# A change to a kernel

A Trainium2 kernel in raw Bass. Each change is traced through the code before it is run; then its result is given, and at the end why.

## The inputs

From the reference program:

~~~python
D_MODEL = 1024
BATCH = 1
SEQ = 256
DEPTH = 2
N_A_LAYERS = DEPTH // 2
N_B_LAYERS = DEPTH - N_A_LAYERS
EPS = 1e-6
PLE_DIM = 256
D_FF = ((8 * D_MODEL // 3 + 255) // 256) * 256
A_KEY_DIM = 128
A_HEADS = D_MODEL // A_KEY_DIM
A_VAL_DIM = D_MODEL // A_HEADS
A_WIDTH = A_HEADS * A_KEY_DIM
A_CHUNK = 64
B_HEADS = 16
B_NOPE = 128
B_ROPE = 64
B_VDIM = 128
B_Q_LORA = 512
B_KV_LORA = 256
Q_BLOCK = 128
ROPE_THETA = 10000.0
CHUNK = 64
NORM_EPS = 1e-6
SB_HEADS = 8
SB_HEAD_DIM = 64
SB_WIDTH = SB_HEADS * SB_HEAD_DIM
POOL_WINDOWS = (2, 4, 8, 16)
POOL_GROUPS = len(POOL_WINDOWS)
POOL_WIDTH = D_MODEL - SB_WIDTH
POOL_GROUP_DIM = POOL_WIDTH // POOL_GROUPS
EVEN_IN_WIDTH = 3 * SB_WIDTH + POOL_WIDTH
EVEN_MIX_WIDTH = SB_WIDTH + POOL_WIDTH
GLA_HEADS = 4
GLA_KEY_WIDTH = D_MODEL // 2
GLA_VALUE_WIDTH = D_MODEL
GLA_KEY_DIM = GLA_KEY_WIDTH // GLA_HEADS
GLA_VALUE_DIM = GLA_VALUE_WIDTH // GLA_HEADS
GLA_GATE_RANK = 16
GLA_TAU = 16.0
FFN_HIDDEN = 2816
CONV_WIDTH = 3
def setup_inputs(seed=0):
    out = dict(first_inputs(seed))
    for name, value in second_inputs(seed + 1).items():
        if name != "x":
            out[name + "_2"] = value
    return out
def setup_inputs(seed=0):
    import zlib
    import numpy as np
    out = dict(_drawn_inputs(seed))
    spreads = {}
    factors = {'a_out_gain': 3.8,
     'kv_norm_in': 8.0,
     'kv_latent_norm': 8.0,
     'b_q_norm': 8.0,
     'mix_norm_even_2': 3.008,
     'sb_q_gain_2': 8.0,
     'sb_k_gain_2': 8.0,
     'mix_norm_odd_2': 3.156,
     'gla_b_a_2': 8.0,
     'gla_o_gain_2': 6.632,
     'ffn_norm_2': 2.941,
     'ffn_conv_b_2': 5.959}
    for name, (base, spread) in spreads.items():
        noise = np.random.default_rng([zlib.crc32(name.encode()), seed]).standard_normal(out[name].shape)
        drawn = base * np.exp(spread * noise) if base else spread * noise
        out[name] = __import__('jax').numpy.asarray(drawn.astype(out[name].dtype))
    for name, factor in factors.items():
        out[name] = (out[name] * factor).astype(out[name].dtype)
    return out
~~~

## The kernel

This version passes the check below. Parts that the changes do not touch are left out, as marked.

~~~python
import numpy as np
from contextlib import ExitStack
import concourse.bass as bass
from concourse import mybir
F32 = mybir.dt.float32
F32R = mybir.dt.float32r
I32 = mybir.dt.int32
ALU = mybir.AluOpType
ACT = mybir.ActivationFunctionType
AX = mybir.AxisListType
P = 128
SEQ = 256
# ... lines 13 to 18 left out
A_HEADS = 8
# ... lines 20 to 23 left out
GLA_HEADS = 4
# ... lines 25 to 55 left out
    def mixer(name, n, proj, out, first, loop, last, opening=None):
# ... lines 57 to 131 left out
for _name, _cols in (("mean1024", P), ("freq", 1), ("mean256", P), ("mean512", P), ("mean128", P), ("mean64", P), ("ident", P),
                     ("rotate", P), ("later", P), ("ones", P), ("restart", SEQ), ("visible", 3 * P),
# ... lines 134 to 138 left out
def build(nc, weights, xT, pT, positions, params, pool_w, w_a2, consts, level_mask, out, phases=PHASES):
# ... lines 140 to 154 left out
    with ExitStack() as ctx:
# ... lines 156 to 181 left out
        h_val = sb("h_val", [P, 2, SEQ])
# ... lines 183 to 202 left out
        wk = ctx.enter_context(nc.psum_tensor("wk", [P, 4, 512], F32))
# ... lines 204 to 207 left out
        def const(name, a=0, b=None):
            c0, n = CONSTS[name]
            return cst[:, c0 + a:c0 + (n if b is None else b)]
        def param(name, col=0, n=1):
            c0 = PARAMS[name][0]
            if type(col) is int:
                return par[:, c0 + col:c0 + col + n]
            return par[:, bass.ds(col + c0, n)]
        def over_tokens(ap, n):
            return ap.unsqueeze(1).to_broadcast([P, n, SEQ])
# ... lines 218 to 249 left out
        def use_tiles(pe, seg, i, first, handlers, signal=None, at_tile=None, wide=1):
            n_real = len(seg.tiles(0))
            for n, handler in enumerate(handlers):
                k, at = divmod(first + n * wide, seg.T)
                slot, turn = stream_at(seg, i, k)
                if at == 0:
                    pe.wait_ge(S(f"lo_ready{slot}"), turn + 1)
                assert at + wide <= seg.T
                cols = slice(at * P, (at + wide) * P)
                last = handler(w_hi[slot][:, cols], w_lo[slot][:, cols])
                at += wide - 1
                t = k * seg.T + at
                if at == seg.T - 1 or t == n_real - 1:
                    last.then_inc(S("unit_used"), 1)
                elif t == at_tile:
                    last.then_inc(S(signal), 1)
        def channel_tile(dst, a_hi, a_lo, start=False, stop=True):
            def go(hi, lo):
                nc.tensor.matmul(dst, hi, a_hi, start=start, stop=False, skip_group_check=True)
                nc.tensor.matmul(dst, hi, a_lo, start=False, stop=False, skip_group_check=True)
                return nc.tensor.matmul(dst, lo, a_hi, start=False, stop=stop, skip_group_check=True)
            return go
        def token_tile(dst_of, a_hi, a_lo, start=False):
            def go(hi, lo):
                for b in range(TB):
                    tok = slice(b * P, b * P + P)
                    nc.tensor.matmul(dst_of(b), a_hi[:, tok], hi, start=start and b == 0, stop=False, skip_group_check=True)
                    nc.tensor.matmul(dst_of(b), a_hi[:, tok], lo, start=False, stop=False, skip_group_check=True)
# ... lines 278 to 280 left out
        def out_tiles(n_k):
            return [channel_tile(acc[:, n // 2, n % 2 * SEQ:n % 2 * SEQ + SEQ], h_hi[:, k, :], h_lo[:, k, :])
                    for k in range(n_k) for n in range(KD)]
        def last_outputs(pe, seg, n_k):
            hs = out_tiles(n_k)
# ... lines 286 to 313 left out
        def scale_of(name, k):
            gain, col = NORM_OF[name]
            return both_gains[:, k:k + 1] if behind_final(name) else param(gain, col + k)
        def act_x(act, name, k):
            x_ready(act, name, k // 2 + 1)
            act_free_xhi(act, name)
            nc.scalar.activation(x_of(name)[0][:, k, :], x[:, k, :], ACT.Copy, scale=scale_of(name, k)).then_inc(S("xg_hi"), 1)
        def dve_x(v, name, k):
            v.wait_ge(S("xg_hi"), xg_base[name] + k + 1)
            hi, lo = x_of(name)
            nc.vector.scalar_tensor_tensor(lo[:, k, :], x[:, k, :], scale_of(name, k), hi[:, k, :].bitcast(F32),
# ... lines 325 to 372 left out
        def act_rstd_behind_final(act, name):
# ... lines 374 to 378 left out
            nc.scalar.activation(fin_r1_sq, fin_ln, ACT.Exp, scale=-1.0).then_inc(S("final_r1"), 1)
            nc.scalar.activation(fin_r1, fin_ln, ACT.Exp, scale=-0.5).then_inc(S("final_r1"), 1)
# ... lines 381 to 383 left out
            nc.scalar.activation(fin_r2, fin_ln_2, ACT.Exp, scale=-0.5).then_inc(S("final_r2"), 1)
# ... lines 385 to 391 left out
        def dve_final(v):
            for k in range(KD):
                nc.vector.scalar_tensor_tensor(x[:, k, :], x[:, k, :], param("final_norm", k), fin_r1[:, 0:SEQ],
# ... lines 395 to 399 left out
        def act_squares(act, name):
# ... lines 401 to 403 left out
            elif behind_final(name):
                need(act, "sumsq", nn - 1)
                for k in range(KD):
                    last = nc.scalar.activation(tmp[:, k, :], x[:, k, :], ACT.Square, scale=param("final_norm", k))
# ... lines 408 to 411 left out
        def act_rstd(act, name):
# ... lines 413 to 417 left out
            bank = norm_bank(name)
            nc.scalar.activation(ln_ms[:, :], bank[:, 0:SEQ], ACT.Ln, bias=eps[:, :]).then_inc(S("ln_mean"), 1)
            nc.scalar.activation(ln_tok[:, :], bank[:, SEQ:SEQ + 2 * TB], ACT.Ln, bias=eps[:, :]).then_inc(S("ln_mean"), 1)
            act.wait_ge(S("ln_mean"), 2 * nn + 2)
            nc.scalar.activation(rstd[:, :], ln_ms[:, :], ACT.Exp, scale=-0.5).then_inc(S("rstd_ready"), 1)
            nc.scalar.activation(rstd_tok[:, :], ln_tok[:, :], ACT.Exp, scale=-0.5).then_inc(S("rstd_ready"), 1)
# ... lines 424 to 457 left out
        def pe_mean(pe, name):
# ... lines 459 to 461 left out
            total, bank = norm_sum(name)
# ... lines 463 to 465 left out
            nc.tensor.matmul(bank[:, 0:SEQ], const("mean1024"), total, start=True, stop=True, skip_group_check=True)
            for b in range(TB):
                last = nc.tensor.matmul(bank[:, SEQ + 2 * b:SEQ + 2 * b + 2], total[:, b * P:b * P + P], const("mean1024", 0, 2),
# ... lines 469 to 489 left out
        def pe_ffn(pe, name):
# ... lines 491 to 493 left out
            def up(seg, i, j, opening=False):
                for half in range(2):
                    need(pe, "up_read", 2 * (n0 + j) - 1 + half)
                    hs = []
                    for k in range(KD):
                        for n in range(2):
                            bank = wk[:, half + 2 if opening and name in same_norm else half, :]
                            hs.append(channel_tile(bank[:, n * SEQ:n * SEQ + SEQ], xs_hi[:, k, :], xs_lo[:, k, :],
# ... lines 502 to 526 left out
            with pe.Fori(0, NJ - 1) as j:
                up(loop, j, j + 1)
                pe.wait_ge(S("h_lo_ready"), 2 * j + (2 * n0 + 1))
                use_tiles(pe, loop, j, 32, out_tiles(2)[:KD], "half_out_used", 39)
                pe.wait_ge(S("h_lo_ready"), 2 * j + (2 * n0 + 2))
                use_tiles(pe, loop, j, 40, out_tiles(2)[KD:])
            pe.wait_ge(S("h_lo_ready"), 2 * (n0 + NJ) - 1)
            use_tiles(pe, last, 0, 0, out_tiles(2)[:KD])
# ... lines 535 to 540 left out
        def act_ffn(act, name, conv):
# ... lines 542 to 544 left out
            def group(j):
                if conv:
                    for half in range(2):
# ... lines 548 to 550 left out
                        for n in range(2):
                            tile = j * 2 + (22 * half + n)
                            col = (tile + 44 * conv_index[name]) * 4
                            nc.scalar.activation(cv[half][:, n, :], src[:, n, 2:258], ACT.Identity, scale=param("conv", col + 2),
                                                 bias=param("conv", col + 3)).then_inc(S("conv_last"), 1)
# ... lines 556 to 562 left out
            def hidden(j, used, half_used=0):
# ... lines 564 to 568 left out
                nc.scalar.activation(h_hi[:, 0, :], h_val[:, 0, :], ACT.Copy).then_inc(S("h_hi_ready"), 1)
                need(act, "unit_used", used)
                nc.scalar.activation(h_hi[:, 1, :], h_val[:, 1, :], ACT.Copy).then_inc(S("h_hi_ready"), 1)
# ... lines 572 to 592 left out
        def dve_ffn(v, name, conv):
# ... lines 594 to 597 left out
            def group(seg, i, j, ahead=()):
                bank = banks[2:4] if seg is first and name in same_norm else banks[0:2]
# ... lines 600 to 606 left out
                nc.vector.tensor_tensor(ff_gate[:, :, o:o + SEQ], bank[0], over_tokens(rstd[:, :], 2), ALU.mult).then_inc(S("up_read"), 1)
# ... lines 608 to 614 left out
                nc.vector.tensor_tensor(ff_up[:, :, o:o + SEQ], bank[1], over_tokens(rstd[:, :], 2), ALU.mult).then_inc(S("up_read"), 1)
# ... lines 616 to 619 left out
                if conv:
                    for half in range(2):
                        src = (ff_gate, ff_up)[half]
                        for n in range(2):
# ... lines 624 to 627 left out
                            nc.vector.scalar_tensor_tensor(cv[2 + half][:, n, :], src[:, n, 1:257], param("conv", col + 1),
# ... lines 629 to 633 left out
                        for n in range(2):
                            col = (j * 2 + (22 * half + n) + 44 * conv_index[name]) * 4
                            v.wait_ge(S("conv_one"), 4 * (c0 + j) + 2 * half + n + 1)
                            nc.vector.scalar_tensor_tensor(cv[4 + half][:, n, :], src[:, n, 0:256], param("conv", col),
# ... lines 638 to 647 left out
                nc.vector.tensor_tensor(h_val[:, :, :], ff_act, cv[5] if conv else ff_up[:, :, 0:SEQ], ALU.mult).then_inc(S("h_ready"), 1)
                for k in range(2):
                    v.wait_ge(S("h_hi_ready"), 2 * (n0 + j) + (k + 1))
                    nc.vector.tensor_tensor(h_lo[:, k, :], h_val[:, k, :], h_hi[:, k, :].bitcast(F32), ALU.subtract).then_inc(S("h_lo_ready"), 1)
# ... lines 652 to 667 left out
        class Steps:
            def __init__(self, sem, *names):
                self.sem, self.names = sem, names
            def done(self, ins, name):
                assert name in self.names
                ins.then_inc(S(self.sem), 1)
            def after(self, eng, i, name):
                need(eng, self.sem, i * len(self.names) + (self.names.index(name) + 1))
        def scan(out_, decay, add, first=0.0):
            return nc.vector.tensor_tensor_scan(out_, decay, add, first, ALU.mult, ALU.add)
        def mul(out_, a, b):
            return nc.vector.tensor_tensor(out_, a, b, ALU.mult)
# ... lines 680 to 688 left out
        def mixer_segs(name):
            return [segs[f"{name}.{s}"] for s in ("proj0", "proj1", "loop", "out0", "out1")]
        def out_used(name, i):
            _, _, loop, out0, _ = mixer_segs(name)
            if type(i) is int:
                if i == 0:
                    return 0
                if i == loop.n + 1:
                    return out0.unit(0, 1)
# ... lines 698 to 708 left out
            return [h for group in zip(*hs) for h in group]
        def x_tiles(dst, start, tokens=False):
            if tokens:
                return [token_tile(dst, x_hi[:, k, :], x_lo[:, k, :], start and k == 0) for k in range(KD)]
            return [channel_tile(dst, x_hi[:, k, :], x_lo[:, k, :], start and k == 0) for k in range(KD)]
        hg_f, hg_r, hg_q, hg_k, hg_lf, hg_b, hg_ex, hg_qt, hg_kt, hg_st, hg_v, hg_g, hg_sg, hg_sq, hg_ln, hg_rms, hg_n = take(
# ... lines 715 to 721 stand in the diff
        HG_A_OUT_GATE = Steps("hgrn_gate_sigmoid", "sigmoid")
        HG_A_SQUARE = Steps("hgrn_square", "square")
# ... lines 724 to 731 stand in the diff
        def halves(ap, m):
            view = ap.rearrange("p (n h m) -> p n h m", h=2, m=m)
            return view[:, :, 0, :], view[:, :, 1, :]
        def pe_hgrn(pe):
            proj0, _, loop, out0, out1 = mixer_segs("hgrn")
            kt, qt = tiles(hg_kt, 8), tiles(hg_qt, 8)
            def round_(i, rnd):
                for slot, level in enumerate(HG_ROUNDS[rnd]):
                    b, n = divmod(slot, 2)
                    for blk in range(TB):
                        tok = slice(blk * P, blk * P + P)
                        keys, queries = (kt[:, level, tok], qt[:, level, tok]) if level < LEVELS else (hg_k[:, tok], hg_q[:, tok])
                        c = (2 * n + blk) * P
                        last = nc.tensor.matmul(wk[:, 2 + b, c:c + P], keys, queries, start=(n == 0 and blk == 0), stop=True,
                                                skip_group_check=True)
                HG_P_SCORES.done(last, ("round_a", "round_b")[rnd])
            def mean(i):
                HG_A_SQUARE.after(pe, i, "square")
                HG_P_MEAN.done(nc.tensor.matmul(wk[:, 3, 0:SEQ], const("mean128"), hg_sq, start=True, stop=True,
                                                skip_group_check=True), "mean")
            f_q = side_by_side(x_tiles(wk[:, 0, 0:SEQ], True), x_tiles(wk[:, 0, SEQ:512], False))
            def body(i, has_next=True, has_last=True):
                seg = proj_place("hgrn", i + 1)
                if has_next:
                    if has_last:
                        HG_V_GATHER.after(pe, i - 1, "across")
                    else:
                        HG_V_PREP.after(pe, i, "q")
                    use_tiles(pe, *seg, 0, f_q[:8])
                if has_last:
                    mean(i - 1)
                if has_next:
                    use_tiles(pe, *seg, 8, f_q[8:], "hgrn_f_q_done", 15)
                if has_next and not has_last:
                    HG_V_VALUES.after(pe, i, "gate")
# ... lines 767 to 792 stand in the diff
                                             skip_group_check=True), "o")
            token_x = x_tiles(lambda b: wk[:, 1, SEQ + b * P:SEQ + b * P + P], False, tokens=True)
            opening_tiles(pe, "hgrn", (proj0, 0), f_q, 2)
            use_tiles(pe, proj0, 0, 16, x_tiles(wk[:, 1, 0:SEQ], True))
            pe_mean(pe, "hgrn")
            pe_clear_acc(pe, "hgrn")
            use_tiles(pe, proj0, 0, 24, token_x)
            body(0, has_last=False)
            with pe.Fori(0, loop.n) as r:
                body(r + 1)
            body(A_HEADS - 1, has_next=False)
            mean(A_HEADS - 1)
            HG_V_OUT.after(pe, A_HEADS - 1, "lo")
            last_outputs(pe, out1, 1)
        def act_hgrn(act):
            proj0, proj1, loop, out0, out1 = mixer_segs("hgrn")
            def rms(i):
# ... lines 810 to 816 stand in the diff
                HG_A_GATES.done(nc.scalar.activation(hg_r[:, SEQ:512], hg_f, ACT.Sigmoid, scale=-1.0), "minus_f")
            def out_sigmoid(i):
                HG_V_VALUES.after(act, i, "gate")
                HG_V_OUT.after(act, i - 1, "y")
                HG_A_OUT_GATE.done(nc.scalar.activation(hg_sg, hg_g, ACT.Sigmoid), "sigmoid")
            def log_f(i):
                h = bass.ds(i, 1)
                HG_A_GATES.after(act, i, "f")
                HG_A_GATES.done(nc.scalar.activation(hg_lf, hg_r[:, 0:SEQ], ACT.Ln, scale=one_lb[:, h], bias=lb[:, h]), "log_f")
            def decays(i):
                HG_V_PREP.after(act, i, "diff")
                HG_A_GATES.done(nc.scalar.activation(hg_ex, hg_diff, ACT.Exp), "decays")
# ... lines 829 to 831 left out
            def hi(i):
                HG_V_OUT.after(act, i, "y")
                need(act, "unit_used", out_used("hgrn", i))
                HG_A_OUT.done(nc.scalar.activation(h_hi[:, 0, :], h_val[:, 0, :], ACT.Copy), "hi")
            def body(i):
                rms(i - 1)
# ... lines 838 to 849 left out
            HG_A_0.done(nc.scalar.activation(small[:, 16:24], small[:, 32:40], ACT.Exp), "e0")
            HG_A_0.done(nc.scalar.activation(small[:, 24:32], small[:, 40:48], ACT.Exp), "e1")
# ... lines 852 to 869 left out
            rms(A_HEADS - 2)
            out_sigmoid(A_HEADS - 1)
            hi(A_HEADS - 2)
            square(A_HEADS - 1)
            round_next(act, out0, 0, 0)
            rms(A_HEADS - 1)
            hi(A_HEADS - 1)
        def dve_hgrn(v):
# ... lines 878 to 880 left out
            diff_q, diff_k = hg_diff[:, 0:1024], hg_diff[:, 1024:2048]
            def f(i):
                if type(i) is int and i == 0:
                    v.wait_ge(S("mean"), norm_index["hgrn"] + 1)
                else:
                    v.wait_ge(S("hgrn_f_q_done"), i)
# ... lines 887 to 893 stand in the diff
                HG_A_GATES.after(v, i, "log_f")
                HG_V_PREP.done(scan(hg_b, const("restart"), hg_lf), "b")
                HG_V_PREP.after(v, i, "b")
                for level in range(LEVELS):
                    m = 64 >> level
                    lower, upper = halves(hg_b, m)
                    last = lower[:, :, m - 1:m].to_broadcast([P, P // m, m])
                    c = slice(level * P, level * P + P)
                    nc.vector.tensor_tensor(diff_q[:, c].rearrange("p (n m) -> p n m", m=m), upper, last, ALU.subtract)
                    nc.vector.tensor_tensor(diff_k[:, c].rearrange("p (n m) -> p n m", m=m), last, lower, ALU.subtract)
                nc.vector.tensor_copy(diff_q[:, 896:1024], hg_b[:, P:SEQ])
                HG_V_PREP.done(nc.vector.tensor_tensor(diff_k[:, 896:1024], hg_b[:, P - 1:P].to_broadcast([P, P]), hg_b[:, 0:P],
                                                       ALU.subtract), "diff")
            def scaled(i):
                HG_A_GATES.after(v, i, "decays")
                for level in range(LEVELS + 1):
                    m = 64 >> level if level < LEVELS else P
                    q_up, k_low = halves(hg_q, m)[1], halves(hg_k, m)[0]
                    qt_up, kt_low = halves(tiles(hg_qt, 8)[:, level, :], m)[1], halves(tiles(hg_kt, 8)[:, level, :], m)[0]
                    c = slice(level * P, level * P + P)
                    mul(qt_up, q_up, hg_ex[:, c].rearrange("p (n m) -> p n m", m=m))
                    c = slice(1024 + level * P, 1024 + level * P + P)
                    last = mul(kt_low, k_low, hg_ex[:, c].rearrange("p (n m) -> p n m", m=m))
                HG_V_PREP.done(last, "scaled")
            def value_gate(i):
# ... lines 919 to 922 left out
                HG_V_VALUES.done(mul(hg_g, wk[:, 1, 0:SEQ], rstd[:, :]), "gate")
            def gather(i, rnd):
                HG_P_SCORES.after(v, i, ("round_a", "round_b")[rnd])
                for n, level in enumerate(HG_ROUNDS[rnd]):
                    if n:
                        HG_V_GATHER.after(v, i, "ab"[rnd] + str(n - 1))
                    elif rnd:
                        HG_V_GATHER.after(v, i, "a3")
                    nc.vector.tensor_copy(small[:, 63:64], small[:, 62:63])
# ... lines 932 to 954 stand in the diff
                    q(i + 1)
# ... lines 956 to 964 stand in the diff
                    HG_A_OUT_GATE.after(v, i, "sigmoid")
                    value_gate(i + 1)
            HG_A_0.after(v, 0, "e1")
            HG_V_0.done(nc.vector.tensor_tensor(small[:, 48:56], small[:, 16:24], small[:, 24:32], ALU.add), "sum")
            HG_V_0.after(v, 0, "sum")
            HG_V_0.done(nc.vector.reciprocal(small[:, 56:64], small[:, 48:56]), "recip")
            HG_V_0.after(v, 0, "recip")
            HG_V_0.done(mul(lb, small[:, 16:24], small[:, 56:64]), "lb")
# ... lines 973 to 975 left out
            nc.vector.memset(hg_qt, 0.0)
            nc.vector.memset(hg_kt, 0.0)
            HG_V_0.done(nc.vector.memset(hg_st, 0.0), "zeroed")
            HG_V_0.after(v, 0, "zeroed")
            v.wait_ge(S("mask_landed"), 16)
            f(0)
# ... lines 982 to 994 stand in the diff
        def dve_hgrn_bounds(v):
            l0, l1 = param("a_lb_logits", 0, 8), param("a_lb_logits", 8, 8)
            top = small[:, 48:56]
            HG_V_0.done(nc.vector.tensor_tensor(top, l0, l1, ALU.max), "max")
            HG_V_0.after(v, 0, "max")
            HG_V_0.done(nc.vector.tensor_tensor(small[:, 32:40], l0, top, ALU.subtract), "m0")
            HG_V_0.done(nc.vector.tensor_tensor(small[:, 40:48], l1, top, ALU.subtract), "m1")
        pl_gate, pl_sig = take(512, 512)
        PL_V = Steps("ple_gate", "scaled", "mixed", "added")
        PL_A = Steps("ple_sigmoid", "sigmoid")
# ... lines 1005 to 1027 left out
        def act_ple(act, name):
# ... lines 1029 to 1035 left out
            for i in range(4):
                for k in range(2 * i - 2, 2 * i) if i else ():
                    act_x(act, after_ple(name), k)
                PL_V.after(act, 4 * p0 + i, "scaled")
                PL_V.after(act, 4 * p0 + i - 1, "mixed")
                PL_A.done(nc.scalar.activation(pl_sig, pl_gate, ACT.Sigmoid), "sigmoid")
# ... lines 1042 to 1047 left out
        def dve_ple(v, name):
            gate, p0 = segs[name + ".gate"], ple_index[name]
            v.wait_ge(S("rstd_ready"), 2 * norm_index[name] + 2)
            for i in range(4):
# ... lines 1052 to 1054 left out
                PL_A.after(v, 4 * p0 + i - 1, "sigmoid")
                PL_V.done(nc.vector.tensor_tensor(tiles(pl_gate, 2), tiles(acc[:, i, :], 2), over_tokens(rstd[:, :], 2), ALU.mult), "scaled")
                PL_A.after(v, 4 * p0 + i, "sigmoid")
                PL_V.done(mul(acc[:, i, :], pl_sig, wk[:, i, :]), "mixed")
# ... lines 1059 to 1061 left out
        LA_A = Steps("latent_act", "square", "ln", "rms", "hi0", "hi1")
# ... lines 1063 to 1081 left out
        def pe_latent_mean(pe, name):
# ... lines 1083 to 1085 left out
            for k in range(nk):
                last = nc.tensor.matmul(wk[:, 0, 0:SEQ], const(mean), la_sq[:, k * SEQ:k * SEQ + SEQ], start=(k == 0), stop=(k == nk - 1),
                                        skip_group_check=True)
            LA_PE.done(last, "mean")
            if name == "kv":
                pe.wait_ge(S("kr_scaled"), 1)
                nc.tensor.matmul(wk[:, 1, SEQ:512], const("rotate"), kr_in, start=True, stop=True, skip_group_check=True).then_inc(S("kr_rotated"), 1)
# ... lines 1093 to 1095 left out
        def act_latent(act, name):
# ... lines 1097 to 1112 left out
            LA_A.done(nc.scalar.activation(la_rms, la_ln, ACT.Exp, scale=-0.5), "rms")
            for half in range(2):
                LA_V.after(act, li, f"normed{half}")
                k0, k1 = half * nk // 2, (half + 1) * nk // 2
                LA_A.done(nc.scalar.activation(hi[:, k0:k1, :], tiles(la_n[:, k0 * SEQ:k1 * SEQ], nk // 2), ACT.Copy), f"hi{half}")
        def dve_latent(v, name):
            seg, li = segs[name], latent_index[name]
            nk, _, gain, hi, lo = latent_of(name)
# ... lines 1121 to 1125 left out
            LA_V.done(nc.vector.tensor_tensor(lat[:, 0:2, :], tiles(wk[:, 0, :], 2), over_tokens(rstd[:, :], 2), ALU.mult), "first")
            if name == "kv":
                LA_V.done(nc.vector.memset(la_ln, 0.0), "second")
                mul(kr_in, wk[:, 1, 0:SEQ], rstd[:, :]).then_inc(S("kr_scaled"), 1)
                v.wait_ge(S("kr_rotated"), 1)
                v.wait_ge(S("angles_ready"), 2)
                mul(kr_a, kr_in, cos[:, :])
                mul(kr_b, wk[:, 1, SEQ:512], sin[:, :]).then_inc(S("kr_turned"), 1)
# ... lines 1134 to 1137 left out
            LA_A.after(v, li, "rms")
            for half in range(2):
                for k in range(half * nk // 2, (half + 1) * nk // 2):
                    last = nc.vector.scalar_tensor_tensor(la_n[:, k * SEQ:k * SEQ + SEQ], lat[:, k, :], param(gain, k), la_rms, ALU.mult, ALU.mult)
                LA_V.done(last, f"normed{half}")
            for half in range(2):
                LA_A.after(v, li, f"hi{half}")
                k0, k1 = half * nk // 2, (half + 1) * nk // 2
                LA_V.done(nc.vector.tensor_tensor(lo[:, k0:k1, :], tiles(la_n[:, k0 * SEQ:k1 * SEQ], nk // 2),
                                                  hi[:, k0:k1, :].bitcast(F32), ALU.subtract), f"lo{half}")
        def dve_angles(v):
# ... lines 1149 to 1157 left out
            link(nc.vector.tensor_scalar(ang, ang, const("freq"), None, ALU.mult))
# ... lines 1159 to 1179 left out
        ML_V_OUT = Steps("mla_head_out", "o", "lo")
# ... lines 1181 to 1186 left out
        ml_mask = const("score_mask")
# ... lines 1188 to 1193 left out
        def pe_mla(pe):
            proj0, _, loop, out0, out1 = mixer_segs("mla")
# ... lines 1196 to 1215 left out
            def rotate(i):
                ML_V_PROJ.after(pe, i, "qr0")
                ML_P_ROT.done(nc.tensor.matmul(wk[:, 1, SEQ:512], const("rotate"), ml_qr0, start=True, stop=True, skip_group_check=True), "rot")
# ... lines 1219 to 1231 left out
            def transpose(i):
                ML_V_SOFT.after(pe, i, "p")
                for h in range(2):
                    for c in range(3):
                        last = nc.tensor.transpose(wk[:, 2 + h, c * P:c * P + P], ml_p[:, h * 384 + c * P:h * 384 + c * P + P], const("ident"))
# ... lines 1237 to 1245 left out
            def body(i, has_next=True, has_last=True):
                scores(i)
                if has_next:
# ... lines 1249 to 1251 left out
                if has_next:
                    rotate(i + 1)
                if has_last:
                    ML_V_OUT.after(pe, i - 1, "lo")
                    if has_next:
                        use_tiles(pe, loop, i - 1, 20, out_tiles(2))
                    else:
                        use_tiles(pe, out0, 0, 0, out_tiles(2))
# ... lines 1260 to 1263 left out
            body(0, has_last=False)
            with pe.Fori(0, loop.n) as r:
                body(r + 1)
            body(B_PAIRS - 1, has_next=False)
            ML_V_OUT.after(pe, B_PAIRS - 1, "lo")
            use_tiles(pe, out1, 0, 0, out_tiles(2)[:KD])
            last_outputs(pe, out1, 2)
        def act_mla(act):
            proj0, proj1, loop, out0, out1 = mixer_segs("mla")
            def exp(i):
                ML_V_SOFT.after(act, i, "neg")
                ML_V_SOFT.after(act, i - 1, "p")
                for h in range(2):
                    for b, (c, n) in enumerate(((0, P), (P, SEQ))):
                        c += h * 384
                        last = nc.scalar.activation(ml_e[:, c:c + n], ml_s[:, c:c + n], ACT.Exp, bias=ml_nm[:, 2 * b + h:2 * b + h + 1],
                                                    accum_out=ml_sum[:, 2 * b + h:2 * b + h + 1])
                ML_A_EXP.done(last, "exp")
            def hi(i):
                ML_V_OUT.after(act, i, "o")
                need(act, "unit_used", out_used("mla", i))
                ML_A_OUT.done(nc.scalar.activation(h_hi[:, :, :], h_val[:, :, :], ACT.Copy), "hi")
# ... lines 1286 to 1300 left out
            round_next(act, out0, 0, 0)
            hi(B_PAIRS - 1)
        def dve_mla(v):
# ... lines 1304 to 1316 left out
            def rotate(i):
                ML_V_PROJ.after(v, i, "qr0")
                mul(ml_qa, ml_qr0, cos[:, :])
                ML_P_ROT.after(v, i, "rot")
                ML_V_ROT.done(mul(ml_qb, wk[:, 1, SEQ:512], sin[:, :]), "turned")
                ML_V_ROT.after(v, i, "turned")
                ML_V_ROT.done(nc.vector.tensor_tensor(ml_qr, ml_qa, ml_qb, ALU.add), "qr")
            def scores(i):
                ML_P_SCORES.after(v, i, "scores")
                mask = ml_mask.unsqueeze(1).to_broadcast([P, 2, 384])
# ... lines 1327 to 1342 left out
            def out(i):
                ML_P_O.after(v, i, "o")
                ML_V_OUT.done(nc.vector.tensor_copy(h_val[:, :, :], tiles(wk[:, 0, :], 2)), "o")
            def lo(i):
                ML_V_OUT.after(v, i, "o")
                ML_A_OUT.after(v, i, "hi")
                ML_V_OUT.done(nc.vector.tensor_tensor(h_lo[:, :, :], h_val[:, :, :], h_hi[:, :, :].bitcast(F32), ALU.subtract), "lo")
            def body(i, has_next=True, has_last=True):
                if has_last:
# ... lines 1352 to 1354 left out
                if has_last:
                    lo(i - 1)
                scores(i)
                if has_next:
                    nope(i + 1)
                softmax(i)
                if has_next:
# ... lines 1362 to 1365 left out
                if has_next:
# ... lines 1367 to 1370 left out
            body(0, has_last=False)
            with v.Fori(0, loop.n) as r:
                body(r + 1)
            body(B_PAIRS - 1, has_next=False)
            out(B_PAIRS - 1)
            lo(B_PAIRS - 1)
# ... lines 1377 to 1385 left out
        EV_A_RMS = Steps("even_act_rms", "ln", "rms")
# ... lines 1387 to 1394 left out
        EV_V_OUT = Steps("even_out", "o", "pooled", "pool", "lo")
        def per_head(ap):
            return ap.rearrange("p (h c) -> p h c", h=2)
        ev_visible = const("visible").unsqueeze(1).to_broadcast([P, 2, 384])
        def pe_even(pe):
            proj0, _, loop, out0, out1 = mixer_segs("even")
            qk_tiles = side_by_side(x_tiles(wk[:, 0, 0:SEQ], True), x_tiles(wk[:, 0, SEQ:512], False))
            v_tiles = x_tiles(lambda b: wk[:, 1, b * SEQ:b * SEQ + SEQ], True, tokens=True)
            def mean(i):
                EV_A_SQUARE.after(pe, i, "square")
                EV_P_MEAN.done(nc.tensor.matmul(wk[:, 0, :], const("mean64"), ev_sq, start=True, stop=True, skip_group_check=True), "mean")
# ... lines 1406 to 1413 left out
            def later(i):
                EV_V_STICK.after(pe, i, "m")
                for h in range(2):
                    m, dst = ev_m[:, h * 384:h * 384 + 384], wk[:, 2 + h, :]
                    nc.tensor.matmul(dst[:, 0:SEQ], const("later"), m[:, 0:SEQ], start=True, stop=False, skip_group_check=True)
                    nc.tensor.matmul(dst[:, P:SEQ], const("ones"), m[:, SEQ:384], start=False, stop=True, skip_group_check=True)
                    last = nc.tensor.matmul(dst[:, SEQ:384], const("later"), m[:, SEQ:384], start=False, stop=True, skip_group_check=True)
                EV_P_LATER.done(last, "later")
            def o(i):
# ... lines 1423 to 1433 left out
                band = const("band", i * 384, i * 384 + 384)
# ... lines 1435 to 1449 left out
            for i in range(SB_PAIRS):
# ... lines 1451 to 1461 left out
                if i:
                    EV_V_OUT.after(pe, i - 1, "lo")
                    if i + 1 < SB_PAIRS:
                        use_tiles(pe, *seg, 32, out_tiles(2))
                    else:
                        use_tiles(pe, out0, 0, 0, out_tiles(2))
                pool(i)
            EV_V_OUT.after(pe, SB_PAIRS - 1, "lo")
            use_tiles(pe, out1, 0, 0, out_tiles(2)[:KD])
            last_outputs(pe, out1, 2)
        def act_even(act):
            proj0, proj1, loop, out0, out1 = mixer_segs("even")
# ... lines 1474 to 1477 left out
            def rms(i):
# ... lines 1479 to 1482 left out
                EV_A_RMS.done(nc.scalar.activation(ev_rms, ev_ln, ACT.Exp, scale=-0.5), "rms")
            def softplus(i):
# ... lines 1485 to 1488 left out
                EV_A_SOFTPLUS.done(nc.scalar.activation(ev_l, ev_a, ACT.Exp, scale=-1.0), "exp")
                EV_A_SOFTPLUS.after(act, i, "exp")
                EV_A_SOFTPLUS.done(nc.scalar.activation(ev_a, ev_l, ACT.Ln, bias=1.0), "ln")
            def weights(i):
                EV_V_LATER.after(act, i, "arg")
                EV_V_LATER.after(act, i - 1, "masked")
                EV_A_W.done(nc.scalar.activation(ev_w, ev_arg, ACT.Exp), "w")
            def hi(i):
                EV_V_OUT.after(act, i, "pool")
                need(act, "unit_used", out_used("even", i))
                EV_A_OUT.done(nc.scalar.activation(h_hi[:, :, :], h_val[:, :, :], ACT.Copy), "hi")
# ... lines 1500 to 1503 left out
            rms(0)
            round_next(act, proj0, 0, 1)
            for i in range(SB_PAIRS):
# ... lines 1507 to 1513 left out
                if i + 1 < SB_PAIRS:
                    rms(i + 1)
                    for k in range(seg.per):
                        round_next(act, seg, at, k)
                else:
                    round_next(act, out0, 0, 0)
            hi(SB_PAIRS - 1)
        def dve_even(v):
            dve_rstd(v, "even")
            nc.vector.tensor_scalar(sb_gain, param("sb_q_gain_2"), 0.125, None, ALU.mult).then_inc(S("even_gain"), 1)
# ... lines 1524 to 1527 left out
            def normed(i):
                EV_A_RMS.after(v, i, "rms")
                EV_P_Z.after(v, i - 1, "z")
                EV_V_NORMED.done(nc.vector.scalar_tensor_tensor(ev_q, ev_qk[:, 0:SEQ], sb_gain, ev_rms[:, 0:SEQ], ALU.mult, ALU.mult), "q")
                EV_V_NORMED.done(nc.vector.scalar_tensor_tensor(ev_k, ev_qk[:, SEQ:512], param("sb_k_gain_2"), ev_rms[:, SEQ:512],
                                                                ALU.mult, ALU.mult), "k")
# ... lines 1534 to 1557 left out
            def out(i):
                EV_P_O.after(v, i, "o")
                EV_A_OUT.after(v, i - 1, "hi")
                EV_V_OUT.after(v, i - 1, "lo")
                EV_V_OUT.done(nc.vector.tensor_copy(h_val[:, 0, :], wk[:, 2, 0:SEQ]), "o")
                EV_P_O.after(v, i, "pooled")
                EV_V_OUT.done(nc.vector.tensor_copy(ev_pool, wk[:, 0, 0:SEQ]), "pooled")
            def pool(i):
                EV_P_O.after(v, i, "pool")
                EV_V_OUT.done(nc.vector.tensor_scalar(h_val[:, 1, :], wk[:, 0, SEQ:512], param("pool_scale_2", i), None, ALU.mult), "pool")
            def lo(i):
                EV_A_OUT.after(v, i, "hi")
                EV_V_OUT.done(nc.vector.tensor_tensor(h_lo[:, :, :], h_val[:, :, :], h_hi[:, :, :].bitcast(F32), ALU.subtract), "lo")
            qk(0)
            normed(0)
# ... lines 1573 to 1609 left out
        def pe_odd(pe):
            proj0, _, loop, out0, out1 = mixer_segs("odd")
# ... lines 1612 to 1660 left out
            for i in range(GLA_HEADS):
                has_next = i + 1 < GLA_HEADS
# ... lines 1663 to 1684 left out
        def act_odd(act):
            proj0, proj1, loop, out0, out1 = mixer_segs("odd")
# ... lines 1687 to 1710 left out
            def rms(i):
# ... lines 1712 to 1729 left out
            for i in range(GLA_HEADS):
                has_next = i + 1 < GLA_HEADS
# ... lines 1732 to 1753 left out
        def dve_odd(v):
# ... lines 1755 to 1757 left out
            mul(od_low, wk[:, 2, 0:SEQ], rstd[:, :]).then_inc(S("odd_low_ready"), 1)
# ... lines 1759 to 1781 left out
                OD_V_KEYS.done(nc.vector.tensor_scalar(od_be, od_b[:, CH - 1:SEQ:CH], 1.0 / 16, None, ALU.mult), "ends")
# ... lines 1783 to 1803 left out
            def normed(i):
                OD_A_OUT.after(v, i, "rms")
                OD_V_OUT.after(v, i - 1, "y")
                OD_V_OUT.done(nc.vector.tensor_tensor(tiles(od_n, 2), tiles(wk[:, 3, :], 2), over_tokens(od_rms, 2), ALU.mult), "normed")
            def y(i):
                OD_V_OUT.after(v, i, "normed")
                OD_A_SILU.after(v, i, "silu")
                OD_A_OUT.after(v, i - 1, "hi")
                OD_V_OUT.after(v, i - 1, "lo")
                for n in range(2):
                    last = nc.vector.scalar_tensor_tensor(h_val[:, n, :], od_n[:, n * SEQ:n * SEQ + SEQ], param("gla_o_gain_2", n),
                                                          od_sr[:, n * SEQ:n * SEQ + SEQ], ALU.mult, ALU.mult)
                OD_V_OUT.done(last, "y")
            def lo(i):
                OD_A_OUT.after(v, i, "hi")
                OD_V_OUT.done(nc.vector.tensor_tensor(h_lo[:, :, :], h_val[:, :, :], h_hi[:, :, :].bitcast(F32), ALU.subtract), "lo")
# ... lines 1820 to 1825 left out
            for i in range(GLA_HEADS):
                has_next = i + 1 < GLA_HEADS
# ... lines 1828 to 1846 left out
        def _(sp):
            tables_behind = segs[angles_in + ".loop"] if angles_in else next(iter(segs.values()))
            for s in segs.values():
# ... lines 1850 to 1859 left out
                for i in range(straight):
                    for k in range(s.per):
                        load(i, k, i * s.per + k, stream_at(s, i, k)[1])
                        if s.unit(i, k) == 0:
                            sp.dma_start(par[:, :], params).then_inc(S("params_landed"), 16)
                            sp.dma_start(x[:, :, :], xT).then_inc(S("x_landed"), 16)
                            sp.dma_start(pos_i[:, :], positions.to_broadcast([P, SEQ])).then_inc(S("pos_landed"), 16)
# ... lines 1867 to 1984 left out
def _constants():
# ... lines 1986 to 2000 left out
    restart = np.ones((P, SEQ))
    restart[:, ::P] = 0.0
    c["restart"] = restart
    before = (j < s) * 1.0
# ... lines 2005 to 2063 left out
~~~

## The check

Each version is built for the chip and then run in the instruction-level simulator with its race detector on. The run must end, and the outputs must be finite and agree with the reference within bounds. A version can fail by a data race, a semaphore race, a deadlock, NaN or inf, wrong values, a read of memory that it has not written, or a refusal by the build. The simulator fills memory that was never written with NaN and refuses most reads of bytes that still belong to an earlier tile.

## Change 1, to the kernel above

~~~diff
--- before.py
+++ after.py
@@ -715,7 +715,7 @@
             256, 512, 256, 256, 256, 256, 2048, 2048, 2048, 384, 256, 256, 256, 256, 256, 256, 256)
         hg_diff = tmp[:, :, :].rearrange("p k t -> p (k t)")
         HG_ROUNDS = ((LEVELS, 0, 1, 2), (3, 4, 5, 6))
-        HG_P_SCORES = Steps("hgrn_scores", "round_a", "across", "round_b")
+        HG_P_SCORES = Steps("hgrn_scores", "round_a", "round_b", "across")
         HG_P_O = Steps("hgrn_o", "o")
         HG_P_MEAN = Steps("hgrn_o_mean", "mean")
         HG_A_GATES = Steps("hgrn_sigmoids", "f", "minus_f", "log_f", "decays")
@@ -724,8 +724,8 @@
         HG_A_OUT = Steps("hgrn_act_out", "ln", "rms", "hi")
         HG_V_PREP = Steps("hgrn_prepared", "f", "q", "k", "b", "diff", "scaled")
         HG_V_VALUES = Steps("hgrn_values", "v", "gate")
-        HG_V_GATHER = Steps("hgrn_gathered", "a0", "a1", "a2", "a3", "across", "b0", "b1", "b2", "b3")
-        HG_V_OUT = Steps("hgrn_out", "normed", "y", "lo")
+        HG_V_GATHER = Steps("hgrn_gathered", "a0", "a1", "a2", "a3", "b0", "b1", "b2", "b3", "across")
+        HG_V_OUT = Steps("hgrn_out", "scale", "y", "lo")
         HG_V_0 = Steps("hgrn_setup", "max", "m0", "m1", "sum", "recip", "lb", "one_minus", "zeroed")
         HG_A_0 = Steps("hgrn_act_setup", "e0", "e1")
         lb, one_lb = small[:, 0:8], small[:, 8:16]
@@ -767,26 +767,24 @@
                     use_tiles(pe, *seg, 16, x_tiles(wk[:, 1, 0:SEQ], True) + token_x)
                 HG_V_PREP.after(pe, i, "scaled")
                 if has_last:
-                    HG_V_OUT.after(pe, i - 1, "normed")
+                    HG_V_OUT.after(pe, i - 1, "y")
                 round_(i, 0)
                 if has_next and has_last:
                     HG_V_VALUES.after(pe, i, "gate")
                     use_tiles(pe, *seg, 16, x_tiles(wk[:, 1, 0:SEQ], True) + token_x)
+                if not has_next:
+                    HG_V_OUT.after(pe, i - 1, "lo")
+                    use_tiles(pe, out0, 0, 0, out_tiles(1))
+                HG_V_GATHER.after(pe, i, "a3")
+                round_(i, 1)
+                if has_last and has_next:
+                    HG_V_OUT.after(pe, i - 1, "lo")
+                    use_tiles(pe, *seg, 32, out_tiles(1))
                 if has_next:
-                    HG_V_PREP.after(pe, i + 1, "q")
-                else:
-                    HG_V_GATHER.after(pe, i - 1, "across")
+                    HG_V_PREP.after(pe, i + 1, "diff")
                 HG_P_SCORES.done(nc.tensor.matmul(wk[:, 0, 0:P], kt[:, LEVELS, 0:P], qt[:, LEVELS, P:SEQ], start=True, stop=True,
                                                   skip_group_check=True), "across")
-                HG_V_GATHER.after(pe, i, "a3")
-                round_(i, 1)
-                if has_last:
-                    HG_V_OUT.after(pe, i - 1, "lo")
-                    if has_next:
-                        use_tiles(pe, *seg, 32, out_tiles(1))
-                    else:
-                        use_tiles(pe, out0, 0, 0, out_tiles(1))
-                HG_V_GATHER.after(pe, i, "b3")
+                HG_V_GATHER.after(pe, i, "across")
                 HG_V_VALUES.after(pe, i, "v")
                 nc.tensor.matmul(wk[:, 2, 0:SEQ], hg_v[:, 0:P], hg_st[:, 0:SEQ], start=True, stop=False, skip_group_check=True)
                 HG_P_O.done(nc.tensor.matmul(wk[:, 2, P:SEQ], hg_v[:, P:SEQ], hg_st[:, SEQ:384], start=False, stop=True,
@@ -810,7 +808,7 @@
                 HG_P_MEAN.after(act, i, "mean")
                 HG_A_OUT.done(nc.scalar.activation(hg_ln, wk[:, 3, 0:SEQ], ACT.Ln, bias=eps[:, :]), "ln")
                 HG_A_OUT.after(act, i, "ln")
-                HG_A_OUT.done(nc.scalar.activation(hg_rms, hg_ln, ACT.Exp, scale=-0.5), "rms")
+                HG_A_OUT.done(nc.scalar.activation(wk[:, 3, 0:SEQ], hg_ln, ACT.Exp, scale=-0.5), "rms")
             def sigmoids(i):
                 HG_V_PREP.after(act, i, "f")
                 HG_A_GATES.done(nc.scalar.activation(hg_r[:, 0:SEQ], hg_f, ACT.Sigmoid), "f")
@@ -887,7 +885,8 @@
                 HG_V_PREP.done(mul(hg_f, wk[:, 0, 0:SEQ], rstd[:, :]), "f")
             def q(i):
                 HG_V_PREP.done(nc.vector.scalar_tensor_tensor(hg_q, wk[:, 0, SEQ:512], A_SCALE, rstd[:, :], ALU.mult, ALU.mult), "q")
-            def prepare(i):
+            def prepare(i, bank=0):
+                hg_b = wk[:, bank, 0:SEQ]
                 HG_A_GATES.after(v, i, "minus_f")
                 h = bass.ds(i, 1)
                 HG_V_PREP.done(nc.vector.tensor_scalar(hg_k, hg_r[:, SEQ:512], one_lb[:, h], None, ALU.mult), "k")
@@ -932,23 +931,21 @@
                     data = wk[:, 2 + n // 2, n % 2 * SEQ:n % 2 * SEQ + SEQ].rearrange("p (b t) -> p b t", b=2)
                     HG_V_GATHER.done(nc.vector.copy_predicated(blocks, mask8[:, level, :].unsqueeze(1).to_broadcast([P, 2, P]), data),
                                      "ab"[rnd] + str(n))
-            def normed(i):
+            def y(i):
+                HG_A_OUT_GATE.after(v, i, "sigmoid")
                 HG_A_OUT.after(v, i, "rms")
-                HG_V_OUT.done(mul(hg_n, wk[:, 2, 0:SEQ], hg_rms), "normed")
-            def y(i):
-                HG_V_OUT.after(v, i, "normed")
-                HG_A_OUT_GATE.after(v, i, "sigmoid")
-                HG_V_OUT.done(nc.vector.scalar_tensor_tensor(h_val[:, 0, :], hg_n, param("a_out_gain"), hg_sg, ALU.mult, ALU.mult), "y")
+                HG_V_OUT.done(mul(hg_n, wk[:, 3, 0:SEQ], hg_sg), "scale")
+                HG_V_OUT.after(v, i, "scale")
+                HG_V_OUT.done(nc.vector.scalar_tensor_tensor(h_val[:, 0, :], wk[:, 2, 0:SEQ], param("a_out_gain"), hg_n, ALU.mult, ALU.mult), "y")
             def lo(i):
                 HG_A_OUT.after(v, i, "hi")
                 HG_V_OUT.done(nc.vector.tensor_tensor(h_lo[:, 0, :], h_val[:, 0, :], h_hi[:, 0, :].bitcast(F32), ALU.subtract), "lo")
             def body(i, has_next=True, has_last=True):
                 if has_last:
-                    normed(i - 1)
+                    y(i - 1)
                 if has_next:
                     f(i + 1)
                 if has_last:
-                    y(i - 1)
                     HG_P_O.after(v, i - 1, "o")
                 gather(i, 0)
                 if has_next:
@@ -956,9 +953,9 @@
                     prepare(i + 1)
                 if has_last:
                     lo(i - 1)
+                gather(i, 1)
                 HG_P_SCORES.after(v, i, "across")
                 HG_V_GATHER.done(nc.vector.tensor_copy(hg_st[:, P:SEQ], wk[:, 0, 0:P]), "across")
-                gather(i, 1)
                 if has_next:
                     scaled(i + 1)
                     HG_P_O.after(v, i, "o")
@@ -982,13 +979,12 @@
             q(0)
             unit_done(v, proj0, 0, 2)
             value_gate(0)
-            prepare(0)
+            prepare(0, bank=2)
             scaled(0)
             body(0, has_last=False)
             with v.Fori(0, loop.n) as r:
                 body(r + 1)
             body(A_HEADS - 1, has_next=False)
-            normed(A_HEADS - 1)
             y(A_HEADS - 1)
             lo(A_HEADS - 1)
             return dve_add_acc(v, "hgrn", 1.0, out1)
~~~

### Trace

1. The diff, hunk by hunk.
   - `HG_P_SCORES` becomes round_a, round_b, across.
   - `HG_V_GATHER` puts "across" last of nine. `HG_V_OUT` renames "normed" to "scale".
   - PE body: `round_(i, 0)` waits for "y" of i-1. `round_(i, 1)` and the out tiles now precede the "across" matmul, which waits for "diff" of i+1. The o matmuls wait for "across".
   - ACT `rms` writes `wk[:, 3, 0:SEQ]` (bank 3) in place of `hg_rms`.
   - DVE `prepare(i, bank=0)` binds a local `hg_b = wk[:, bank, 0:SEQ]` (PSUM).
   - DVE `normed` and `y` merge. `hg_n` is now bank 3 times `hg_sg`, and `h_val` is bank 2 times gain times `hg_n`.
   - DVE body: `y(i - 1)` comes before `f(i + 1)`, and `gather(i, 1)` before the "across" copy.
   - The opening uses `prepare(0, bank=2)`, and the last `normed` call goes.

2. Do the step counters still match issue order? PE issues round_a, round_b, across, so head 0 has values 1, 2, 3 and head 1 has 4, 5, 6. DVE issues a0..a3, b0..b3, across: 1..9, then 10..18. In `gather(i, 1)` the wait on "a3" at i=0 is 4. The o matmuls at i=7 wait for 72, which is also the last increment. `HG_V_OUT` stays at three per head: scale, y, lo. No printed line outside the diff names "normed" on this semaphore. Names and counts agree.

3. Can the moved PE work lock up? Middle trip, i=3.
   - PE does round_a, tiles 16 onward, waits for a3, and issues round_b. It then waits for "lo" of head 2, runs `out_tiles(1)`, and waits for "diff" of head 4.
   - DVE does y(2), f(4), gather a, q(4), prepare(4), lo(2), gather b.
   - f(4) needs `hgrn_f_q_done`, issued at the start of this PE body. y(2) needs rms(2), from `mean(2)` between the f_q halves. Neither depends on a later PE instruction.
   - In the last trip, i=7, PE waits for lo(6) before round_b. DVE reaches lo(6) before gather b, so that wait is met.
   - The `out0` tiles preceded o before the change too. The printed DVE body has nothing that produces their weights after gather b; the rest of that stream is left out. No cycle appears in the printed lines.

4. Is bank 0 safe as the home of the running sum? For i+1 ≥ 1, f and q read both halves of bank 0 on DVE before the scan overwrites columns 0:256.
   - PE had finished tile 15 there before `hgrn_f_q_done`.
   - Its next bank 0 write, the "across" matmul, waits for `HG_V_PREP.after(pe, i + 1, "diff")`, which follows every read of the sum.
   - The f_q tiles after that wait for the "across" copy.
   - In the last trip no "diff" wait is issued, but the "a3" wait at value 67 exceeds across of head 6 at 63, and scaled(7) has been waited for.
   
   PE and DVE are separated by waits here.

5. Why bank 2 for head 0, and is it ordered? PE needs only "q" of head 0 before writing head 1's f_q into bank 0, so bank 0 could be overwritten. Bank 2 is next written by `round_(0, 0)`, after "scaled" of head 0, which follows all the diffs. Which bank an earlier statistics use takes through `norm_bank` is in left-out lines. ACT's rstd depends on it and f(0) uses rstd before log_f. The printed dependencies close this one.

6. Bank 3 and the new `y`. PE mean(i-1) writes bank 3 after square(i-1), which uses o(i-1); o follows the "across" copy and so both gathers. ACT reads it with Ln, waits for "ln", and writes fp32 back, a legal 4-byte PSUM write. DVE waits for "rms", then reads bank 3 with `hg_sg` in SBUF. After the "scale" wait it reads bank 2 with `hg_n` in SBUF. Each of these two instructions has one PSUM tensor input, and `param("a_out_gain")` is a pointer scalar. PE's round_a then waits for "y", so banks 2 and 3 are not overwritten early. These accesses hold.

7. Are `hg_st` and the reused scaled tiles preserved? The "across" copy writes columns 128:256 and precedes o, which waits for its count. scaled(i+1) follows that copy, which waited for PE's across and therefore for round_b issued before it; matmuls complete in program order. `qt` and `kt` are no longer being read. Closed.

8. Are the operands in `prepare` legal now that `hg_b` is PSUM? The scan reads `const("restart")` and `hg_lf` from SBUF and writes fp32 PSUM, which is allowed. The next lines are `lower, upper = halves(hg_b, m)`, `last = lower[:, :, m - 1:m].to_broadcast(...)`, and `nc.vector.tensor_tensor(diff_q..., upper, last, ALU.subtract)`. The local name shadows the SBUF one, so `upper` and `last` are both views of `wk`, that is, of PSUM. For level 0 of head 0, m=64 and both lie in bank 2: in0 is columns 64:128 and 192:256, in1 is columns 63 and 191 broadcast.

9. Is `last` perhaps a pointer scalar, which would not count? No: it is passed as a full broadcast tensor `[P, P // m, m]` to `tensor_tensor`. The PSUM page of the Trainium skill says a VectorE instruction may take at most one tensor input from PSUM, and that with two the second reads as zeros without an error. The next line, `last, lower`, has the same shape of problem, as does `hg_b[:, P - 1:P].to_broadcast([P, P]), hg_b[:, 0:P]` after the loop. That is two illegal pairs per level plus one for the whole block, in every head. If executed under that rule, diff_q would be `upper` alone, still finite, so decays would be wrong without NaN.

10. Weighing. The semaphore counts, bank reuse and wait graph close in the printed lines. What remains is certain on every schedule: `tensor_tensor` with both inputs in PSUM, first in `prepare(0, bank=2)`. That is an operand pair the hardware does not support. A builder that checks operands meets it before anything runs, so refusal is the expected first failure. If no such check exists, the alternative is wrong values, or a pass should the simulator read both views. Whether the builder checks this is not stated, which limits the confidence.

Verdict before the run: the build refuses it (chance of passing: 25 in 100).

### Result

The version was refused by the build.

~~~text
AssertionError: tensor_tensor: in0 and in1 cannot both be in PSUM; an instruction reads at most one non-scalar input from PSUM (copy one to SBUF first)
  line 1936, in build: @block.vector
  line 1963, in _: update = MIXERS[kind][2](v)
  line 982, in dve_hgrn: prepare(0, bank=2)
  line 901, in prepare: nc.vector.tensor_tensor(diff_q[:, c].rearrange("p (n m) -> p n m", m=m), upper, last, ALU.subtract)
~~~

## Trying a fix

Steps 8 and 9 found it: `upper` and `last` at line 901, reached from `prepare(0, bank=2)` at line 982, are both PSUM views. The local `hg_b = wk[:, bank, 0:SEQ]` sets off every such pair, so removing it returns them all to SBUF.

~~~diff
--- before.py
+++ after.py
@@ -886,6 +886,5 @@
             def q(i):
                 HG_V_PREP.done(nc.vector.scalar_tensor_tensor(hg_q, wk[:, 0, SEQ:512], A_SCALE, rstd[:, :], ALU.mult, ALU.mult), "q")
-            def prepare(i, bank=0):
-                hg_b = wk[:, bank, 0:SEQ]
+            def prepare(i):
                 HG_A_GATES.after(v, i, "minus_f")
                 h = bass.ds(i, 1)
@@ -980,5 +979,5 @@
             unit_done(v, proj0, 0, 2)
             value_gate(0)
-            prepare(0, bank=2)
+            prepare(0)
             scaled(0)
             body(0, has_last=False)
~~~

All the subtractions then read the SBUF `hg_b` that the passing kernel used, and no step count or allocation changes. The wait for "diff" still covers the bank 0 reads of "q". The reordered rounds, the in-place bank 3 write and the merged `y` remain. A race or a lockup in left-out lines is the risk; the printed waits close, which favours a pass. Chance of passing: 85 in 100.

The patched version passed the check.

The pass confirms that with the sum back in SBUF the builder accepts every pair and the reordered rounds run clean; the patched version was not run on a chip. The patch cures the fault. It gives up the sum's place in PSUM, so the wait for "diff" before the "across" matmul now orders more than bank 0 needs: "q" would cover it. Copying the broadcast operand to SBUF would be another mend.

## Why change 1 failed

The rule is that a VectorE instruction reads at most one non-scalar input from PSUM; the PSUM page of the Trainium skill gives it, and the builder asserts it. Before the change, `hg_b` in `prepare` was the name bound by the `take(` call, whose body is in left-out lines. The same subtractions, with both inputs taken from that name, passed the build, so it was not in PSUM.

On a chip. The build refuses this version, so no program exists and nothing reaches a chip.

The trace in hindsight. The forecast was right. Step 8 decided it by following the shadowed name into `upper` and `last`; step 9 closed the escape that `last` might be a pointer scalar. Steps 8 and 9 hold on recount, as do the counter values in steps 2 and 4. Step 10 left open whether the builder checks operands; the message settles that it does. Step 3 rested on left-out lines for the weights of `out0`. The refusal says nothing about these, but the patched version keeps the same order of PE work and passed. The patched version no longer puts the sum in bank 2, as in step 5, or in bank 0, as in step 4.

To carry over. When a change moves an SBUF buffer to PSUM under its old name, list every VectorE instruction that reads that name and check that no two tensor inputs, broadcast views included, now come from PSUM.
